# A change to a kernel

A Trainium2 kernel in raw Bass. Each change is traced through the code before it is run; then its result is given, and at the end why.

## The inputs

From the reference program:

~~~python
D_MODEL = 1024
BATCH = 1
SEQ = 256
DEPTH = 2
PLE_DIM = 256
N_EVEN = (DEPTH + 1) // 2
N_ODD = DEPTH // 2
DA_HEADS = 4
DA_HEAD_DIM = 64
DA_V_DIM = 2 * DA_HEAD_DIM
DA_QK_WIDTH = DA_HEADS * 2 * DA_HEAD_DIM
DA_WIDTH = DA_HEADS * DA_V_DIM
ROPE_THETA = 500000.0
ROT_DIM = DA_HEAD_DIM // 4
Q_BLOCK = 128
SC_WIDTH = 512
SC_WIDTH_CONV = 3
EVEN_IN_WIDTH = 3 * DA_QK_WIDTH // 2 * 2 // 2 * 0 + DA_QK_WIDTH * 2 + DA_WIDTH + 3 * SC_WIDTH
GM_WIDTH = D_MODEL
GM_GROUPS = 8
GM_GROUP_CH = GM_WIDTH // GM_GROUPS
GM_CHUNK = 128
D_FF = 2816
N_EXPERTS = 8
TOP_K = 2
MOE_BLOCK = 256
RMS_EPS = 1e-6
LN_EPS = 1e-5
HEAD_DIM = 64
D_MIX = D_MODEL
N_MIXERS = 4
N_GROUP_HEADS = D_MIX // (N_MIXERS * HEAD_DIM)
QB = 128
NEG = -1e30
TINY = 1e-30
BIG = 1e9
SWA_HEADS = N_GROUP_HEADS
SWA_KV_HEADS = 2
SWA_WINDOW = 128
MLA_HEADS = N_GROUP_HEADS
MLA_Q_RANK = 3 * D_MODEL // 16
MLA_KV_RANK = D_MODEL // 8
MLA_NOPE = 64
MLA_ROPE = 32
MLA_V = 64
ROPE_THETA_2 = 10000.0
NSA_CMP_LEN = 32
def setup_inputs(seed=0):
    out = dict(first_inputs(seed))
    for name, value in second_inputs(seed + 1).items():
        if name != "x":
            out[name + "_2"] = value
    return out
def setup_inputs(seed=0):
    import zlib
    import numpy as np
    out = dict(_drawn_inputs(seed))
    spreads = {}
    factors = {'ln_ple': 3.44,
     'c_ln_b': 4.944,
     'norm_mix_g_2': 8.0,
     'norm_mlp_g_2': 4.542,
     'b_ada_2': 2.674,
     'swa_sinks_2': 28.112,
     'mla_q_norm_g_2': 8.0,
     'mla_kv_norm_g_2': 8.0,
     'nsa_cmp_pos_k_2': 8.0,
     'nsa_cmp_pos_v_2': 31.15,
     'nsa_cmp_k_w1_2': 4.334,
     'nsa_cmp_k_w2_2': 4.198,
     'final_norm_g_2': 8.293}
    for name, (base, spread) in spreads.items():
        noise = np.random.default_rng([zlib.crc32(name.encode()), seed]).standard_normal(out[name].shape)
        drawn = base * np.exp(spread * noise) if base else spread * noise
        out[name] = jnp.asarray(drawn.astype(out[name].dtype))
    for name, factor in factors.items():
        out[name] = (out[name] * factor).astype(out[name].dtype)
    return out
~~~

## The kernel

This version passes the check below. Parts that the changes do not touch are left out, as marked.

~~~python
import math
from contextlib import ExitStack
import numpy as np
import concourse.bass as bass
from concourse import mybir
F32 = mybir.dt.float32
F32R = mybir.dt.float32r
I32 = mybir.dt.int32
U32 = mybir.dt.uint32
ALU = mybir.AluOpType
ACT = mybir.ActivationFunctionType
AX = mybir.AxisListType
P = 128
D = 1024
S = 256
KT = D // P
QB = S // P
BANK = 512
# ... lines 19 to 21 left out
PAIRS = 3
MOE_PAIRS = 4
F1 = 2816
NE = 8
# ... lines 26 to 30 left out
LN_EPS = 1e-5
# ... lines 32 to 54 left out
W_MOE = W_COUT + 4
W_PLE1 = W_MOE + 3 * J1 * NE
W_BLK = W_PLE1 + 5
B_IN, B_V, B_SMALL, B_CMP, B_OUT, B_MLP = 0, 3, 9, 10, 12, 16
B_ALL = B_MLP + 2 * J2
SLOTS = W_BLK + 2 * B_ALL
# ... lines 61 to 88 left out
def buffers_of_halves():
    moe = range(2 * W_MOE, 2 * W_PLE1)
    buffer = [(m - moe.start) % MOE_PAIRS if m in moe else m % PAIRS for m in range(2 * SLOTS)]
    held, before = {}, []
# ... lines 93 to 107 left out
def slots_by_expert():
    out = []
    for e in range(NE):
# ... lines 111 to 117 left out
for _n, _w in [("gain", 80), ("subln", 1), ("conv", 12), ("invf", 1), ("bs", 8), ("router", 64),
               ("iota", 8), ("c", 8), ("bada", 64), ("mlag", 6), ("pos", 64), ("nsac", 2 * NCMP), ("ident", P),
# ... lines 120 to 122 left out
    _at += _w
NCOLS = _at
FIRST_COLS = COLS["cmpw2"][0]
# ... lines 126 to 132 stand in the diff
        return [("diff", qb, hg) for hg in range(2) for qb in range(QB)]
    return [(kind, qb, 0) for kind in ("swa", "moba", "nsas", "nsaw", "mla", "nsac") for qb in range(QB)]
def score_bank(block_layer, g, i):
    return 0 if block_layer is None or i <= TAIL else 2 * (g % 2)
def mix_bank(block_layer, g):
    return 6 + g % 2 if block_layer is None else 6
# ... lines 139 to 145 left out
def build(nc, a, out):
    stream, consts, pos, lam_in, ln_rows, w_s, sinks, bada_rows, fin_row, x_in = (
        a[n] for n in ("stream", "consts", "pos", "lam", "ln_rows", "w_s", "sinks", "bada_rows", "fin_row", "x"))
    with ExitStack() as ctx:
# ... lines 150 to 153 left out
        ps = ctx.enter_context(nc.psum_tensor("ps", [P, 8, BANK], F32))
# ... lines 155 to 161 left out
        resid = sb("resid", [P, QB, D])
        xT = sb("xT", [P, KT, S])
        rows = sb("rows", [P, QB, D])
# ... lines 165 to 169 left out
        stat = sb("stat", [P, 16])
# ... lines 171 to 180 left out
        mv = sb("mv", [P, 2, 2])
# ... lines 182 to 189 left out
        gate = sb("gate", [P, QB, NE + 1])
        most = sb("most", [P, 8])
# ... lines 192 to 198 left out
        ident = col("ident")
# ... lines 200 to 205 left out
        v_rows = arena[:, 2048:4096].rearrange("p (b n) -> p b n", b=QB)
# ... lines 207 to 243 left out
        def bank(b, n=1):
            return ps[:, b:b + n, :].rearrange("p b n -> p (b n)")
# ... lines 246 to 259 left out
        root_asked = sem("root_asked")
        root_ready = sem("root_ready")
        rows_scaled = sem("rows_scaled")
# ... lines 263 to 299 left out
        resid_ready = sem("resid_ready")
        act_ready = sem("act_ready")
        hid_ready = sem("hid_ready")
        ple_gated = sem("ple_gated")
        gelu_done = sem("gelu_done")
# ... lines 305 to 316 left out
        class Pass:
            def __init__(self, name, chunk, landed, hi_ready, lo_ready, done, first_slot):
# ... lines 319 to 333 left out
                self.merged = sem(name + "merged")
# ... lines 335 to 359 left out
        moe = Pass("moe_", 0, landed, hi_ready, lo_ready, half_done, W_MOE)
# ... lines 361 to 364 left out
        def merge_bank(e, t):
            return 0 if (e, t) == (NE - 1, 1) else 6
        def overflowing(eng):
            eng.wait_ge(routed, 1)
            return eng.value_load(most_i[0:1, 0:1], min_val=0, max_val=S) > P
# ... lines 370 to 375 left out
        def _(sp):
            sp.dma_start(resid[:, :, :], x_in.rearrange("(b p) n -> p b n", p=P)).then_inc(resid_in, 16)
# ... lines 378 to 385 left out
            with sp.If(overflowing(sp)):
                sp.wait_ge(lo_ready, 2 * W_PLE1)
# ... lines 388 to 393 left out
            for t in range(QB):
                sp.wait_ge(out_ready, t + 1)
                sp.dma_start(out[t * P:(t + 1) * P, :], rows[:, t, :]).then_inc(out_done, 16)
            sp.wait_ge(out_done, 16 * QB)
        @block.tensor
        def _(pe):
# ... lines 400 to 410 left out
                              start=True, stop=True)
            def rowsT(k):
# ... lines 413 to 421 stand in the diff
                for f in range(4):
                    turn(0, f)
# ... lines 424 to 432 stand in the diff
                if k != 4:
                    unsplit[0] = KT * NORM_AT[k]
            def x_tile(k):
                if unsplit[0] is not None:
# ... lines 437 to 675 left out
            def ple(layer, n0):
                row_product(n0, 0)
                pe.wait_ge(ple_split, layer + 1)
# ... lines 679 to 684 left out
            pe.wait_ge(ple_gated, 4)
# ... lines 686 to 771 left out
            def moe_turn(s):
                pe.wait_ge(moe.hid_ready, s + 1)
# ... lines 774 to 776 left out
                last.then_inc(moe.hidT_ready, 1)
            def moe_down(s):
                e, j = s // J1, s % J1
                pe.wait_ge(moe.hidT_lo, s + 1)
# ... lines 781 to 789 left out
            def moe_scatter(e, t):
                if t == 0:
                    pe.wait_ge(moe.selT_kept, e + 1)
                    pe.wait_ge(y_split, 2 * e + 2)
                    if e >= 1:
                        pe.wait_ge(moe.merged, 2 * e)
                elif e < NE - 1:
                    pe.wait_ge(moe.merged, 2 * e + 1)
                for h in range(2):
                    c = slice(h * BANK, (h + 1) * BANK)
                    pick = pickT[:, t * P:(t + 1) * P]
                    pe.matmul(ps[:, merge_bank(e, t) + h, :], pick, y_hi[:, c], start=True, stop=False)
                    last = pe.matmul(ps[:, merge_bank(e, t) + h, :], pick, y_lo[:, c], start=False, stop=True)
                last.then_inc(moe.scattered, 1)
            def moe_step(s):
                e, j = s // J1, s % J1
                n, c0 = up_slot(s), P * (e % 2)
                if j == 0:
                    pe.wait_ge(moe.gathered_lo, 2 * e + 2)
                if s >= 2:
                    pe.wait_ge(moe.hid_ready, s - 1)
# ... lines 811 to 816 left out
                if j == 5:
                    for t in range(QB):
                        last = pe.transpose(ps[:, 3, t * P:(t + 1) * P], sel[:, t, :], ident)
                    last.then_inc(moe.selT_ready, 1)
                if j == 7 and e + 1 < NE:
                    pe.wait_ge(moe.merged, 2 * e)
# ... lines 823 to 832 left out
            def expert(w, turn_, x):
# ... lines 834 to 863 left out
                for j in range(J1 + 1):
                    if j < J1:
                        up(n, j % 2, 0)
                    if j == 1:
                        pe.wait_ge(w.merged, e(1, 1))
# ... lines 869 to 883 left out
                for t in range(QB):
                    for h in range(2):
                        last = pe.matmul(ps[:, (4, 2)[t] + h, :], selT[:, t, :], y_rows[:, h * BANK:(h + 1) * BANK],
                                         start=True, stop=True)
                    last.then_inc(w.scattered, 1)
            gather(moe, 1)
            for s in range(STEPS):
# ... lines 891 to 900 stand in the diff
                n0 = W_BLK + l * B_ALL
                if l == 0:
                    pe.wait_ge(ple_gated, 8)
# ... lines 904 to 1037 left out
        def _(dve):
            steps = [0]
            def link(ins):
                steps[0] += 1
                ins.then_inc(dve_step, 1)
                dve.wait_ge(dve_step, steps[0])
            split_at, split_end = [0], [2 * W_PLE1]
# ... lines 1045 to 1062 left out
            def split_to(m_end):
                for m in range(split_at[0], min(m_end, split_end[0])):
                    if m % 2 == 0:
                        for slot in ada_before(m // 2):
                            fold(slot)
                    dve.wait_ge(hi_ready, m + 1)
                    a = m % 2 * HALF
                    hi, lo = half_buffer(m)
                    q = PLACE["work", m // 2]
                    dve.tensor_tensor(lo, ring[:, q % RING, a:a + HALF], hi.bitcast(F32), ALU.subtract)\
                        .then_inc(lo_ready, 1)
                    split_at[0] = m + 1
# ... lines 1075 to 1081 left out
            def root(src, n, scale, eps):
                dve.tensor_scalar(stat[:, 0:n], src, scale, eps, ALU.mult, ALU.add).then_inc(root_asked, 1)
                roots[0] += 1
                dve.wait_ge(root_ready, roots[0])
            norms = [0]
            def sum_of_squares(k, n):
                dve.wait_ge(squared, sum(SQUARES[:k]) + n)
            def ask_root(k, t):
                if k == 6:
                    sum_of_squares(6, 2 * t + 2)
                    m, q = stat[:, 2 * t:2 * t + 1], stat[:, 2 * t + 1:2 * t + 2]
                    dve.tensor_scalar(m, stat[:, 8 + 2 * t:9 + 2 * t], 1.0 / D, RMS_EPS, ALU.mult, ALU.add)
                    link(dve.tensor_scalar(q, stat[:, 9 + 2 * t:10 + 2 * t], 1.0 / D, None, ALU.mult))
                    ins = dve.scalar_tensor_tensor(out=q, in0=m, scalar=RMS_EPS, in1=q, op0=ALU.mult, op1=ALU.add)
                elif t == 0:
                    if SQUARES[k] == 2:
                        link(dve.tensor_tensor_reduce(out=rows[:, 0, :], in0=resid[:, 0, :], in1=resid[:, 0, :],
                                                      scale=1.0, scalar=0.0, op0=ALU.mult, op1=ALU.add,
                                                      accum_out=stat[:, 8:9]))
                    else:
                        sum_of_squares(k, 1)
                    ins = dve.tensor_scalar(stat[:, 0:1], stat[:, 8:9], 1.0 / D, RMS_EPS, ALU.mult, ALU.add)
                else:
                    sum_of_squares(k, SQUARES[k] - 1)
                    link(dve.tensor_scalar(stat[:, 1:2], stat[:, 9:10], 1.0 / D, RMS_EPS, ALU.mult, ALU.add))
                    sum_of_squares(k, SQUARES[k])
                    ins = dve.scalar_tensor_tensor(out=stat[:, 1:2], in0=stat[:, 10:11], scalar=1.0 / D,
                                                   in1=stat[:, 1:2], op0=ALU.mult, op1=ALU.add)
                ins.then_inc(root_asked, 1)
                roots[0] += 1
                asked[t] = roots[0]
            asked = [0, 0]
            def scale(k, t):
                dve.wait_ge(root_ready, asked[t])
                if k == 10:
                    dve.scalar_tensor_tensor(out=rows[:, t, :], in0=resid[:, t, :], scalar=stat[:, t:t + 1],
                                             in1=ln_g, op0=ALU.mult, op1=ALU.mult).then_inc(out_ready, 1)
                else:
                    r = stat[:, 2 * t + 1:2 * t + 2] if k == 6 else stat[:, t:t + 1]
                    src, dst = (rows, resid) if k == 6 else (resid, rows)
                    if k == 4:
                        dve.wait_ge(moe_gain_in, 16)
                        for c in (slice(0, BANK), slice(BANK, D)):
                            ins = dve.scalar_tensor_tensor(out=rows[:, t, c], in0=resid[:, t, c], scalar=r,
                                                           in1=moe_gain[:, c], op0=ALU.mult, op1=ALU.mult)
                            if (t, c.start) != (0, 0):
                                ins.then_inc(rows_scaled, 1)
                        return
# ... lines 1130 to 1142 stand in the diff
                    between()
                if k == 4:
                    for b in range(4):
                        dve.wait_ge(rowsT_ready, 4 * k + b + 1)
                        dve.tensor_copy(xT[:, 2 * b:2 * b + 2, :].rearrange("p f s -> p (f s)"), ps[:, 4 + b, :])\
                            .then_inc(gained, 1)
                    return
                def modulate(f):
                    dve.wait_ge(rowsT_ready, 4 * k + f // 2 + 1)
                    dve.tensor_scalar(xT[:, f, :], ps[:, 4 + f // 2, (f % 2) * S:(f % 2 + 1) * S], gain[:, f:f + 1],
                                      shift[:, f:f + 1], ALU.mult, ALU.add).then_inc(gained, 1)
                turns = {0: (0, 1), 2: (4,), 3: (5,)} if shift is not None else {}
                for f in range(KT):
                    for ahead_ in turns.get(f, ()):
                        modulate(ahead_)
                    dve.wait_ge(normed_hi, KT * NORM_AT[k] + (f + 1 if shift is not None else f // 2 * 2 + 2))
                    hi = x_hi[:, f, :].bitcast(F32)
                    if shift is not None:
                        if f in OWN_TILES:
                            dve.wait_ge(gained, GAINED_AT[k] + OWN_TILES.index(f) + 1)
                        else:
                            dve.wait_ge(modulated, 4 * (k - 6) + ACT_TILES.index(f) + 1)
                        ins = dve.tensor_tensor(x_lo[:, f, :], xT[:, f, :], hi, ALU.subtract)
                    else:
                        ins = dve.scalar_tensor_tensor(out=x_lo[:, f, :], in0=ps[:, 4 + f // 2, (f % 2) * S:(f % 2 + 1) * S],
                                                       scalar=gain[:, f:f + 1], in1=hi, op0=ALU.mult, op1=ALU.subtract)
                    ins.then_inc(normed, 1)
            def gain(k):
                return col("gain", 8 * k, 8)
            branches = [0]
            def add_branch(k, end, gate=None, first_half=0):
                split_to(2 * end)
                branches[0] += 1
                for t in range(QB):
# ... lines 1177 to 1180 left out
                    src = bank(4 + 2 * t, 2)
                    if gate is not None:
                        link(dve.tensor_tensor(rows[:, t, :], src, gate, ALU.mult))
                        src = rows[:, t, :]
                    soon = gate is None or first_half
                    if t == 0:
# ... lines 1187 to 1200 stand in the diff
                def soften(i):
                    kind, qb, hg = groups[i]
                    g = base + i
                    kw = NCMP if kind == "nsac" else P * (qb + 1)
                    src = bank(score_bank(layer, g, i), 2).rearrange("p (u k) -> p u k", u=4)[:, :, 0:kw]
                    sc = score[:, g % 2, :, 0:kw]
                    m = soft[:, g % 4, 0, :]
                    scale = 96.0 ** -0.5 if kind == "mla" else 0.125
# ... lines 1209 to 1226 left out
                    if kind == "nsac":
                        dve.tensor_scalar(m, m, GUARD, -scale, ALU.max, ALU.mult).then_inc(max_ready, 1)
                    else:
                        dve.tensor_scalar(m, m, -scale, None, ALU.mult).then_inc(max_ready, 1)
                def finish(i):
# ... lines 1232 to 1247 left out
                    dst = rows[:, qb, m0:m0 + 256].rearrange("p (u n) -> p u n", u=4)
                    if kind.startswith("nsa"):
                        b = "csw".index(kind[3])
                        if (kind, qb) == ("nsas", 0):
                            dve.wait_ge(gates_ready, layer + 1)
# ... lines 1253 to 1301 left out
            def keep_gated(t):
                for half in range(2):
                    dve.wait_ge(catT_hi, 2 + 2 * t + half + 1)
                    at = slice(None), slice(4 * half, 4 * half + 4), slice(t * P, (t + 1) * P)
                    dve.tensor_tensor(x_lo[at], ps[:, 2 * t + half, :].rearrange("p (f s) -> p f s", f=4),
                                      x_hi[at].bitcast(F32), ALU.subtract).then_inc(catT_kept, 1)
            def keep_cat(count, before, gain=None):
                for n in range(count):
                    dve.wait_ge(catT_hi, before + n + 1)
                    t, h = (n, 0) if count == 2 else (n // 2, n % 2)
                    at = slice(None), slice(4 * h, 4 * h + 4), slice(t * P, (t + 1) * P)
# ... lines 1313 to 1325 left out
            def scale_columns(l, i):
                dve.wait_ge(ada_taken, 2 * l + i + 1)
                dve.scalar_tensor_tensor(out=modg[:, i, :], in0=ada[:, 16 * i + 8:16 * i + 16], scalar=1.0,
                                         in1=gain(6 + 2 * l + i), op0=ALU.add, op1=ALU.mult).then_inc(modg_ready, 1)
# ... lines 1330 to 1428 left out
            dve.tensor_scalar(stat[:, 0:8], stat[:, 8:16], 1.0 / P, RMS_EPS, ALU.mult, ALU.add).then_inc(root_asked, 1)
            roots[0] += 1
            split_to(reach(2 * (W_BCH + 4) + 1))
            dve.wait_ge(root_ready, roots[0])
# ... lines 1433 to 1448 left out
            norm(1, gain(1), next_half=2 * (W_OUT0 + 4) + 2)
            for j in range(J1):
                hidden(j, lambda j: j + 1, W_FFN0 + swiglu_up(j) + 1, True)
            def split_ple(layer):
                split(h_hi[:, 0, :], h_lo[:, 0, :], col("ple", 2 * S * layer, 2 * S)).then_inc(ple_split, 1)
# ... lines 1454 to 1459 stand in the diff
                branches[0] += 1
                for t in range(QB):
# ... lines 1462 to 1465 left out
                    for half in range(2):
                        c = slice(half * BANK, (half + 1) * BANK)
                        dve.wait_ge(ple_gated, 4 * layer + 2 * t + half + 1)
                        link(dve.tensor_tensor(rows[:, t, c], rows[:, t, c], ps[:, 4 + 2 * t + half, :], ALU.mult))
                        ins = dve.tensor_tensor(resid[:, t, c], resid[:, t, c], rows[:, t, c], ALU.add)
                        ins.then_inc(resid_ready, 1)
# ... lines 1472 to 1480 stand in the diff
                take_columns(0, 1)
# ... lines 1482 to 1487 stand in the diff
                dve.wait_ge(gelu_done, 2 * t + 2)
                for half in range(2):
                    ins = dve.bn_stats(bn[:, t, half, :], v_rows[:, t, half * BANK:(half + 1) * BANK])
# ... lines 1491 to 1504 stand in the diff
                dve.tensor_tensor(v_rows[:, t, :], v_rows[:, t, :], ln_b, ALU.add).then_inc(vn_ready, 1)
            split_to(reach(u0 + 5))
            for t in range(QB):
                for half in range(2):
                    dve.wait_ge(gelu_done, 4 + 2 * t + half + 1)
                    dve.wait_ge(spatial_ready, 2 * t + half + 1)
                    for i in range(4):
                        g = 4 * half + i
                        ins = dve.scalar_tensor_tensor(out=rows[:, t, g * P:(g + 1) * P],
# ... lines 1514 to 1550 left out
            dve.memset(most[:, 0:1], 0.0).then_inc(member_ready, 1)
# ... lines 1552 to 1559 left out
            dve.tensor_tensor(place[:, :, 0:NE], place[:, :, 0:NE], member[:, :, :], ALU.add).then_inc(routed, 1)
            dve.wait_ge(routed, 1)
            def select(w, n):
                rank = col("slot", w.chunk * P, P)
                e = slice(n, n + 1) if isinstance(n, int) else bass.ds(n, 1)
                for t in range(QB):
                    pl = place[:, t, e]
                    ins = dve.tensor_scalar(sel[:, t, :], rank, pl, None, ALU.is_equal)
                    if w is second_pass:
                        ins = dve.tensor_scalar(selg[:, t, :], rank, pl, gate[:, t, e], ALU.is_equal, ALU.mult)
# ... lines 1570 to 1576 left out
            def moe_lo(s):
                dve.wait_ge(moe.hidT_hi, s + 1)
                c = 256 * (s % 2)
                dve.tensor_tensor(h_lo[:, s % 2, 0:256], ps[:, 2, c:c + 256], h_hi[:, s % 2, 0:256].bitcast(F32),
# ... lines 1581 to 1588 stand in the diff
                    dve.wait_ge(moe.y_kept, 2 * e + h + 1)
                    dve.tensor_tensor(y_lo[:, c], ps[:, 4 + h, :], y_hi[:, c].bitcast(F32), ALU.subtract)\
                        .then_inc(y_split, 1)
            def moe_step(s):
                e, j = s // J1, s % J1
                n = up_slot(s)
                if s >= 1:
                    if j == 1 and e >= 1:
                        split_to(reach(2 * n + 1))
                        split_y(e - 1)
# ... lines 1599 to 1601 left out
                        split_to(reach(2 * (n + 1)))
                        moe_lo(s - 1)
                split_to(reach(2 * (n + 2)))
# ... lines 1605 to 1611 stand in the diff
                if j == 8 and e + 1 < NE:
                    take(moe, [2 * e + 3, 2 * e + 4], P * ((e + 1) % 2))
            def more_experts(w):
                select(w, 0)
                take(w, [1, 2])
                dve.memset(most[:, 2:3], 0.0).then_inc(w.merged, 1)
                with dve.Fori(0, NE // 2) as turn:
                    at = [0]
                    for x in range(2):
                        expert(w, turn, x, at)
            def expert(w, turn, x, at):
                def e(per, plus):
                    return turn * (2 * per) + (x * per + plus)
                def ahead(halves):
                    for m in range(at[0], min(x * EH + halves + PAIRS, BODY)):
                        dve.wait_ge(w.hi_ready, turn * BODY + (2 * w.first + m + 1))
                        a = m % 2 * HALF
                        dve.tensor_tensor(w_lo[:, m % PAIRS, :], ring[:, m // 2 % RING, a:a + HALF],
                                          w_hi[:, m % PAIRS, :].bitcast(F32), ALU.subtract).then_inc(w.lo_ready, 1)
# ... lines 1631 to 1651 left out
                for t in range(QB):
                    dve.wait_ge(w.scattered, e(2, t + 1))
                    ins = dve.tensor_tensor(resid[:, t, :], resid[:, t, :], bank((4, 2)[t], 2), ALU.add)
                ins.then_inc(w.merged, 1)
                dve.wait_ge(w.merged, e(1, 2))
            select(moe, 0)
            take(moe, [1, 2])
            for s in range(STEPS):
# ... lines 1660 to 1680 stand in the diff
            ple(1, 6, gain_finals)
            for l in range(2):
                n0 = W_BLK + l * B_ALL
                if l == 0:
                    norm(6, modg[:, 0, :], ada[:, 0:8], next_half=2 * n0 + 1)
                    for t in range(QB):
                        dve.wait_ge(finals_gained, t + 1)
                        dve.tensor_scalar(resid[:, t, :], rows[:, t, :], stat[:, 2 * t:2 * t + 1], None, ALU.mult)
                else:
# ... lines 1690 to 1692 left out
                    norm(8, modg[:, 0, :], ada[:, 0:8], next_half=2 * n0 + 1, before=first_columns)
                job0 = 10 + IN_SLOTS * l
                h0 = 2 * n0
                lat, roots_of = scratch[:, 3 * S:5 * S], scratch[:, 6 * S:8 * S]
# ... lines 1697 to 1777 left out
        def _(act):
            steps = [0]
            def link(ins):
                steps[0] += 1
                ins.then_inc(act_step, 1)
                act.wait_ge(act_step, steps[0])
            split_at, split_end = [0], [2 * W_PLE1]
            def split_to(m_end):
                for m in range(split_at[0], min(m_end, split_end[0])):
                    q, a = PLACE["work", m // 2], m % 2 * HALF
                    act.wait_ge(landed[q % RING], 16 * (q // RING + 1))
                    if BEFORE[m] >= 0:
                        act.wait_ge(half_done, BEFORE[m] + 1)
                    act.activation(half_buffer(m)[0], ring[:, q % RING, a:a + HALF], ACT.Copy).then_inc(hi_ready, 1)
                    split_at[0] = m + 1
            def slots_done(n):
                split_to(reach(2 * n))
# ... lines 1795 to 1800 stand in the diff
                if k == 6:
                    for t in range(QB):
                        act.wait_ge(resid_ready, added + 2 * t + 2)
                        square(resid[:, t, :], scratch[:, t * D:(t + 1) * D], 8 + 2 * t)
                        act.wait_ge(finals_gained, t + 1)
                        act.wait_ge(squared, sum(SQUARES[:k]) + 2 * t + 1)
                        square(rows[:, t, :], scratch[:, t * D:(t + 1) * D], 9 + 2 * t)
                        if t == 0:
                            split_to(splits)
                    return
                if SQUARES[k] == 3:
                    act.wait_ge(resid_ready, added + 2)
                    square(resid[:, 0, :], scratch[:, 0:D], 8)
                if splits is not None:
                    split_to(splits)
                for h in range(2):
                    if k:
# ... lines 1818 to 1824 stand in the diff
                    act.wait_ge(rowsT_ready, 4 * k + f // 2 + 1)
                    return ps[:, 4 + f // 2, (f % 2) * S:(f % 2 + 1) * S]
                def modulate(f):
                    i = (k - 6) % 2
                    act.activation(xT[:, f, :], tile_(f), ACT.Identity, scale=modg[:, i, f:f + 1],
                                   bias=ada[:, 16 * i + f:16 * i + f + 1]).then_inc(modulated, 1)
                if k >= 6:
                    act.wait_ge(modg_ready, k - 5)
                turns = {0: 2, 2: 3, 4: 6, 6: 7}
                for f in range(KT):
                    if k < 6:
                        ins = act.activation(x_hi[:, f, :], tile_(f), ACT.Copy, scale=col("gain", 8 * k + f, 1))
                    else:
                        if f in turns:
                            modulate(turns[f])
                        if f in OWN_TILES:
                            act.wait_ge(gained, GAINED_AT[k] + OWN_TILES.index(f) + 1)
                        else:
# ... lines 1843 to 1848 stand in the diff
            for l in range(2):
                act.dma_start(sink[:, l, :], sinks[l].partition_broadcast(P)).then_inc(params_in, 16)
# ... lines 1851 to 1853 left out
            def keep_tiles(dst, count, n0, first=0):
                for s in range(first, count):
                    slots_done(n0 + s + 1)
                    act.activation(dst[:, 2 * s:2 * s + 2, :].rearrange("p a s -> p (a s)"),
# ... lines 1858 to 1870 left out
            def attention_parts(layer):
                groups = attention_groups(layer)
                base = GROUP_BASE[0 if layer is None else layer + 1]
                def exps(i):
# ... lines 1875 to 1878 left out
                    for u in range(4):
                        o = head_of(kind, u)
                        sc = score[:, g % 2, u, 0:kw]
                        ins = act.activation(sc, sc, ACT.Exp, bias=soft[:, g % 4, 0, u:u + 1],
                                             scale=96.0 ** -0.5 if kind == "mla" else 0.125,
                                             accum_out=soft[:, g % 4, 1, o:o + 1])
                    ins.then_inc(exp_ready, 1)
                def keep(i):
# ... lines 1887 to 1893 left out
                    act.activation(probT[0:kp, g % 2, 0:4 * nkb, :].rearrange("p a b -> p (a b)"),
                                   bank(4, 2)[0:kp, 0:4 * nkb * P], ACT.Copy).then_inc(probT_kept, 1)
# ... lines 1896 to 1902 left out
            def keep_heads(gain):
                for t in range(QB):
                    act.wait_ge(catT_ready, t + 1)
                    act.activation(h_hi[:, :, :].rearrange("p a (b s) -> p (a b) s", b=2)[:, :, t * P:(t + 1) * P],
                                   ps[:, 4 + 2 * t, :].rearrange("p (f s) -> p f s", f=4),
                                   ACT.Copy, scale=gain).then_inc(catT_hi, 1)
            def keep_cat(count, before, gain=None):
                for n in range(count):
                    act.wait_ge(catT_ready, before + n + 1)
                    t, half = (n, 0) if count == 2 else (n // 2, n % 2)
                    act.activation(x_hi[:, 4 * half:4 * half + 4, t * P:(t + 1) * P],
                                   ps[:, 4 + 2 * t + half, :].rearrange("p (f s) -> p f s", f=4),
                                   ACT.Copy, scale=1.0 if gain is None else gain).then_inc(catT_hi, 1)
# ... lines 1916 to 1928 left out
            act.activation(v1.rearrange("p b n -> p (b n)"), bank(0, 2), ACT.Copy).then_inc(vrows_kept, 1)
# ... lines 1930 to 1950 left out
            norm_hi(1, 2 * (W_OUT0 + 4) + PAIRS)
            for j in range(J1):
# ... lines 1953 to 1961 stand in the diff
                    act.activation(grow[:, n // 2, n % 2 * BANK:(n % 2 + 1) * BANK], ps[:, banks[n], :], ACT.Copy)\
                        .then_inc(gates_kept, 1)
            split_to(2 * W_PLE0 + 1)
            norm_hi(2, 2 * W_PLE0 + PAIRS, lambda: keep_gates(0, (0, 1, 2, 3)))
            ple(0)
            split_to(2 * W_CIN + 1)
            norm_hi(3, 2 * W_CIN + PAIRS)
            act.wait_ge(ada_summed, 2)
            act.dma_start(ln_g, ln_rows[0].partition_broadcast(P)).then_inc(ln_in, 16)
            act.dma_start(ln_b, ln_rows[1].partition_broadcast(P)).then_inc(ln_in, 16)
# ... lines 1972 to 1979 stand in the diff
                    act.activation(x_hi[:, 4 * half:4 * half + 4, t * P:(t + 1) * P],
                                   ps[:, 2 * t + half, :].rearrange("p (f s) -> p f s", f=4), ACT.Copy).then_inc(catT_hi, 1)
# ... lines 1982 to 1987 stand in the diff
            split_to(reach(u0 + 5))
            act.wait_ge(u_first, 1)
# ... lines 1990 to 1999 left out
            square_rows(4, 2 * (W_COUT + 4) + PAIRS)
# ... lines 2001 to 2009 left out
            def moe_hi(s):
                act.wait_ge(moe.hidT_ready, s + 1)
                c = 256 * (s % 2)
                act.activation(h_hi[:, s % 2, 0:256], ps[:, 2, c:c + 256], ACT.Copy).then_inc(moe.hidT_hi, 1)
            def keep_y(e):
                slots_done(down_slot(e * J1 + J1 - 1) + 1)
                for h in range(2):
                    act.activation(y_hi[:, h * BANK:(h + 1) * BANK], ps[:, 4 + h, :], ACT.Copy).then_inc(moe.y_kept, 1)
            def moe_step(s):
# ... lines 2019 to 2026 left out
                act.activation(act_rows[:, s % 2, :], ps[:, s % 2, 0:256], ACT.Silu).then_inc(moe.act_ready, 1)
                if j == 5:
                    act.wait_ge(moe.selT_ready, e + 1)
                    act.activation(pickT, ps[:, 3, 0:256], ACT.Copy).then_inc(moe.selT_kept, 1)
                if j == 8 and e + 1 < NE:
                    take(moe, [2 * e + 3, 2 * e + 4], P * ((e + 1) % 2))
            def more_experts(w):
                take(w, [1, 2])
                with act.Fori(0, NE // 2) as turn:
                    at = [0]
                    for x in range(2):
                        expert(w, turn, x, at)
            def expert(w, turn, x, at):
                def e(per, plus):
                    return turn * (2 * per) + (x * per + plus)
                def ahead(halves):
                    for m in range(at[0], min(x * EH + halves + PAIRS, BODY)):
# ... lines 2044 to 2046 left out
                        if m >= PAIRS:
                            act.wait_ge(w.done, turn * BODY + (2 * w.first + m + 1 - PAIRS))
# ... lines 2049 to 2072 left out
                for h in range(2):
                    act.activation(y_rows[:, h * BANK:(h + 1) * BANK], ps[:, 4 + h, :], ACT.Copy)\
                        .then_inc(w.y_kept, 1)
                take(w, [e(2, 3), e(2, 4)])
            take(moe, [1, 2])
            for s in range(STEPS):
# ... lines 2079 to 2091 stand in the diff
                split_to(2 * (n0 + B_IN) + 1)
                norm_hi(6 + 2 * l, 2 * (n0 + B_IN) + PAIRS)
                h0 = 2 * n0
# ... lines 2095 to 2100 left out
                act.activation(v2.rearrange("p b n -> p (b n)"), bank(4, 2), ACT.Copy).then_inc(vrows_kept, 1)
# ... lines 2102 to 2105 left out
                act.activation(gates[:, :, 0:12], ps[:, 7, 0:2 * P].rearrange("p (b n) -> p b n", b=2)[:, :, 96:108],
                               ACT.Sigmoid).then_inc(gates_ready, 1)
                keep_input(n0, 3)
                def keep_queries():
                    act.wait_ge(half_done, h0 + 2 * B_SMALL + 1)
                    act.activation(qm.rearrange("p h s -> p (h s)"), bank(2, 2), ACT.Copy).then_inc(mlaheads_kept, 1)
# ... lines 2112 to 2115 left out
                def keep_values():
                    act.wait_ge(half_done, h0 + 2 * B_SMALL + 2)
                    act.activation(vm.rearrange("p b n -> p (b n)"), bank(2), ACT.Copy).then_inc(mlaheads_kept, 1)
# ... lines 2119 to 2159 left out
        def _(pool):
# ... lines 2161 to 2163 left out
            def root(at, w):
                pool.wait_ge(root_asked, roots[0] + 1)
                pool.tensor_tensor(stat[:, at:at + w], stat[:, at:at + w], neghalf[:, 0:w], ALU.pow)\
                    .then_inc(root_ready, 1)
                roots[0] += 1
            def norm_roots(w=1):
                root(0, w)
                root(w, w)
            norm_roots()
            root(0, 8)
            pool.wait_ge(roped, 1)
            pool.memset(acc_gates, 0.0).then_inc(bias_clear, 1)
            for k in (1, 2, 3):
                norm_roots()
# ... lines 2178 to 2184 stand in the diff
            pool.wait_ge(mixed_kept, GROUP_BASE[1] + 12)
            pool.memset(acc_gates, 0.0).then_inc(bias_clear, 1)
# ... lines 2187 to 2208 left out
        both = np.concatenate([w[:, 256 * j:256 * (j + 1)] for w in (w1, w3)], 1)
        out.append([row_tiles(both[0:512], 4), row_tiles(both[512:1024], 4)])
    return out
def lay_out(i):
# ... lines 2213 to 2237 left out
    for l in range(2):
# ... lines 2239 to 2243 left out
        at = 0
# ... lines 2245 to 2289 left out
    half = 8
# ... lines 2291 to 2368 left out
~~~

## The check

Each version is built for the chip and then run in the instruction-level simulator with its race detector on. The run must end, and the outputs must be finite and agree with the reference within bounds. A version can fail by a data race, a semaphore race, a deadlock, NaN or inf, wrong values, a read of memory that it has not written, or a refusal by the build. The simulator fills memory that was never written with NaN and refuses most reads of bytes that still belong to an earlier tile.

## Change 1, to the kernel above

~~~diff
--- before.py
+++ after.py
@@ -126,7 +126,10 @@
 NORM_AT = {k: i for i, k in enumerate((0, 1, 2, 3, 5, 6, 7, 8, 9))}
 GAINED_AT = {4: 0, 6: 4, 7: 8, 8: 12, 9: 16}
 OWN_TILES, ACT_TILES = (0, 1, 4, 5), (2, 3, 6, 7)
-SQUARES = (2, 3, 3, 3, 3, 2, 4, 3, 3, 3, 3)
+SQUARES = (2, 3, 3, 3, 3, 3, 4, 3, 3, 3, 3)
+RAW = (2, 3, 5)
+SCALED_AT = {k: 3 * i for i, k in enumerate(k for k in range(10) if k not in RAW)}
+ROOTS_AT = {2: 5, 3: 7, 5: 12}
 NORMS = ["mix0", "ffn0", "ple0", "mix1", "ffn1", "ple1", "b0mix", "b0mlp", "b1mix", "b1mlp"]
 def attention_groups(block_layer):
     if block_layer is None:
@@ -413,9 +416,12 @@
                 def turn(t, f):
                     at = ps[:, 4 + f // 2, (f % 2) * S + t * P:(f % 2) * S + (t + 1) * P]
                     c = slice(f * P, (f + 1) * P)
-                    return pe.transpose(at, (resid if k == 6 else rows)[:, t, c], ident)
+                    return pe.transpose(at, (resid if k == 6 or k in RAW else rows)[:, t, c], ident)
                 def scaled(n):
-                    pe.wait_ge(rows_scaled, 3 * k + n)
+                    if k in RAW:
+                        pe.wait_ge(resid_ready, 4 * (k - 1) + 1 + n)
+                    else:
+                        pe.wait_ge(rows_scaled, SCALED_AT[k] + n)
                 if k in (1, 4, 6, 7, 9):
                     keep_warm(18, 2)
                 scaled(1)
@@ -424,9 +430,12 @@
                 scaled(2)
                 for f in range(KT):
                     if f == 4:
+                        if k in RAW:
+                            scaled(3)
                         for late in range(4, KT):
                             turn(0, late)
-                        scaled(3)
+                        if k not in RAW:
+                            scaled(3)
                     last = turn(1, f)
                     if f % 2:
                         last.then_inc(rowsT_ready, 1)
@@ -891,10 +900,13 @@
                 moe_step(s)
             moe_turn(STEPS - 1)
             moe_down(STEPS - 1)
-            for t in range(QB):
-                moe_scatter(NE - 1, t)
             with pe.If(overflowing(pe)):
+                for t in range(QB):
+                    moe_scatter(NE - 1, t)
                 more_experts(second_pass)
+            with pe.Else():
+                for t in range(QB):
+                    moe_scatter(NE - 1, t)
             rowsT(5)
             ple(1, W_PLE1)
             for l in range(2):
@@ -1130,13 +1142,14 @@
                     for c in [slice(0, D)] if t == 0 else [slice(0, BANK), slice(BANK, D)]:
                         dve.tensor_scalar(dst[:, t, c], src[:, t, c], r, None, ALU.mult).then_inc(rows_scaled, 1)
             def norm(k, gain, shift=None, next_half=None, before=None, between=None, early=False):
-                if not early:
+                if not early and k not in RAW:
                     ask_root(k, 1)
                 if before is not None:
                     before()
                 if next_half is not None:
                     split_to(next_half)
-                scale(k, 1)
+                if k not in RAW:
+                    scale(k, 1)
                 if next_half is not None:
                     split_to(next_half + 1)
                 if between is not None:
@@ -1187,14 +1200,18 @@
                         dve.tensor_tensor(resid[:, t, :], resid[:, t, :], src, ALU.add).then_inc(resid_ready, 2)
                         if first_half:
                             split_to(2 * end + first_half)
-                    if t == (0 if soon else 1):
+                    if t == (0 if soon else 1) and k not in RAW:
                         ask_root(k, 0)
                     if t == 1:
                         for h in range(2):
                             c = slice(h * BANK, (h + 1) * BANK)
                             dve.tensor_tensor(resid[:, t, c], resid[:, t, c], src[:, c], ALU.add)\
                                 .then_inc(resid_ready, 1)
-                scale(k, 0)
+                if k not in RAW:
+                    scale(k, 0)
+            def late_roots(k):
+                ask_root(k, 0)
+                ask_root(k, 1)
             def attention_parts(layer):
                 groups = attention_groups(layer)
                 base = GROUP_BASE[0 if layer is None else layer + 1]
@@ -1454,6 +1471,7 @@
             add_branch(2, W_FFN0 + 3 * J1)
             norm(2, gain(2), next_half=2 * W_PLE0 + 1)
             split_ple(0)
+            late_roots(2)
             def ple(layer, k, last=None):
                 n = (W_PLE0, W_PLE1)[layer] + 5
                 split_to(2 * n)
@@ -1472,9 +1490,10 @@
                         if last is not None and half == 1:
                             dve.wait_ge(resid_ready, 4 * (k - 1) + 2 * t + 2)
                             last(t)
-                        if (t, half) == (1, 0):
+                        if (t, half) == (1, 0) and k not in RAW:
                             ask_root(k, 0)
-                scale(k, 0)
+                if k not in RAW:
+                    scale(k, 0)
             ple(0, 3)
             def both_columns():
                 take_columns(0, 0)
@@ -1482,6 +1501,7 @@
             norm(3, gain(3), next_half=2 * W_CIN + 1, between=both_columns)
             for i in range(2):
                 scale_columns(0, i)
+            late_roots(3)
             u0 = 2 * (W_CIN + 4)
             split_to(reach(u0))
             for t in range(QB):
@@ -1491,14 +1511,14 @@
                 link(ins)
                 link(dve.bn_aggr(mv[:, t, :], bn[:, t].rearrange("p a b -> p (a b)")))
                 link(dve.tensor_copy(stat[:, 8 + t:9 + t], mv[:, t, 1:2]))
-            dve.tensor_scalar(stat[:, 0:2], stat[:, 8:10], 1.0, LN_EPS, ALU.mult, ALU.add).then_inc(root_asked, 1)
+            dve.tensor_scalar(stat[:, 4:6], stat[:, 8:10], 1.0, LN_EPS, ALU.mult, ALU.add).then_inc(root_asked, 1)
             roots[0] += 1
             split_to(reach(u0 + 1))
             dve.wait_ge(root_ready, roots[0])
             dve.wait_ge(ln_in, 16 * 3)
             for t in range(QB):
                 split_to(reach(u0 + 2 * t + 1))
-                link(dve.tensor_scalar(v_rows[:, t, :], v_rows[:, t, :], mv[:, t, 0:1], stat[:, t:t + 1],
+                link(dve.tensor_scalar(v_rows[:, t, :], v_rows[:, t, :], mv[:, t, 0:1], stat[:, 4 + t:5 + t],
                                        ALU.subtract, ALU.mult))
                 link(dve.tensor_tensor(v_rows[:, t, :], v_rows[:, t, :], ln_g, ALU.mult))
                 split_to(reach(u0 + 2 * t + 2))
@@ -1581,8 +1601,9 @@
                                   ALU.subtract).then_inc(moe.hidT_lo, 1)
             def moe_merge(e, t):
                 dve.wait_ge(moe.scattered, 2 * e + t + 1)
-                dve.scalar_tensor_tensor(out=resid[:, t, :], in0=bank(merge_bank(e, t), 2), scalar=gate[:, t, e:e + 1],
-                                         in1=resid[:, t, :], op0=ALU.mult, op1=ALU.add).then_inc(moe.merged, 1)
+                return dve.scalar_tensor_tensor(out=resid[:, t, :], in0=bank(merge_bank(e, t), 2),
+                                                scalar=gate[:, t, e:e + 1], in1=resid[:, t, :],
+                                                op0=ALU.mult, op1=ALU.add)
             def split_y(e):
                 for h in range(2):
                     c = slice(h * BANK, (h + 1) * BANK)
@@ -1605,7 +1626,7 @@
                 dve.wait_ge(moe.act_ready, s + 1)
                 dve.tensor_tensor(hid_rows[:, s % 2, :], act_rows[:, s % 2, :], ps[:, s % 2, 256:512], ALU.mult)                    .then_inc(moe.hid_ready, 1)
                 if e >= 1 and j in (2, 3):
-                    moe_merge(e - 1, j - 2)
+                    moe_merge(e - 1, j - 2).then_inc(moe.merged, 1)
                 if j == 6 and e + 1 < NE:
                     dve.wait_ge(moe.selT_ready, e + 1)
                     select(moe, e + 1)
@@ -1660,21 +1681,25 @@
                 moe_step(s)
             split_to(reach(2 * down_slot(STEPS - 1)))
             moe_lo(STEPS - 1)
-            more = overflowing(dve)
             split_to(2 * W_PLE1)
-            split_y(NE - 1)
-            for t in range(QB):
-                moe_merge(NE - 1, t)
-            dve.wait_ge(moe.merged, 2 * NE)
-            with dve.If(more):
+            split_end[0] = 2 * SLOTS
+            with dve.If(overflowing(dve)):
+                split_y(NE - 1)
+                for t in range(QB):
+                    moe_merge(NE - 1, t).then_inc(moe.merged, 1)
+                dve.wait_ge(moe.merged, 2 * NE)
                 more_experts(second_pass)
-            split_end[0] = 2 * SLOTS
-            dve.memset(most[:, 1:2], 0.0).then_inc(resid_ready, 4)
-            dve.wait_ge(resid_ready, 20)
-            ask_root(5, 0)
-            scale(5, 0)
-            norm(5, gain(5), next_half=2 * W_PLE1 + 1)
+                split_to(2 * W_PLE1 + 1)
+                dve.memset(most[:, 1:2], 0.0).then_inc(resid_ready, 4)
+            with dve.Else():
+                split_at[0] = 2 * W_PLE1
+                split_y(NE - 1)
+                split_to(2 * W_PLE1 + 1)
+                for t in range(QB):
+                    moe_merge(NE - 1, t).then_inc(resid_ready, 2)
+            norm(5, gain(5))
             split_ple(1)
+            late_roots(5)
             def gain_finals(t):
                 dve.wait_ge(fin_in, 16)
                 dve.tensor_tensor(rows[:, t, :], resid[:, t, :], ln_g, ALU.mult).then_inc(finals_gained, 1)
@@ -1795,6 +1820,8 @@
                 act.wait_ge(half_done, 2 * n)
             def square(src, junk, n):
                 act.activation(junk, src, ACT.Square, accum_out=stat[:, n:n + 1]).then_inc(squared, 1)
+            def roots_of(k):
+                act.wait_ge(root_ready, ROOTS_AT[k] + 2)
             def square_rows(k, splits=None):
                 added = 4 * (k - 1)
                 halves = [slice(h * BANK, (h + 1) * BANK) for h in range(2)]
@@ -1818,7 +1845,10 @@
                         act.wait_ge(resid_ready, added + 3 + h)
                     square(resid[:, 1, halves[h]], scratch[:, D + h * BANK:D + (h + 1) * BANK], 9 + h)
             def norm_hi(k, splits=None, between=None):
-                square_rows(k, splits)
+                if k not in RAW:
+                    square_rows(k, splits)
+                elif splits is not None:
+                    split_to(splits)
                 if between is not None:
                     between()
                 def tile_(f):
@@ -1843,6 +1873,8 @@
                             act.wait_ge(modulated, 4 * (k - 6) + ACT_TILES.index(f) + 1)
                         ins = act.activation(x_hi[:, f, :], xT[:, f, :], ACT.Copy)
                     ins.then_inc(normed_hi, 1)
+                if k in RAW:
+                    square_rows(k)
             act.dma_start(con[:, 0:FIRST_COLS], consts[:, 0:FIRST_COLS]).then_inc(consts_in, 16)
             act.dma_start(posi[:, :], pos.partition_broadcast(P)).then_inc(params_in, 16)
             act.dma_start(lamv[:, :], lam_in.partition_broadcast(P)).then_inc(params_in, 16)
@@ -1953,9 +1985,10 @@
                 activations(j, W_FFN0 + swiglu_up(j) + 1, ACT.Silu, True)
             def ple(layer):
                 slots_done((W_PLE0, W_PLE1)[layer] + 4)
+                roots_of((2, 5)[layer])
                 for b in range(4):
-                    act.activation(rows[:, b // 2, (b % 2) * BANK:(b % 2 + 1) * BANK], ps[:, b, :], ACT.Sigmoid)\
-                        .then_inc(ple_gated, 1)
+                    act.activation(rows[:, b // 2, (b % 2) * BANK:(b % 2 + 1) * BANK], ps[:, b, :], ACT.Sigmoid,
+                                   scale=stat[:, b // 2:b // 2 + 1]).then_inc(ple_gated, 1)
             def keep_gates(l, banks):
                 for n in range(4):
                     act.wait_ge(gates_summed, 4 * l + n + 1)
@@ -1972,8 +2005,8 @@
             act.dma_start(ws, w_s).then_inc(ln_in, 16)
             def gelu(dst, b0, t):
                 for half in range(2):
-                    act.activation(dst[:, t, half * BANK:(half + 1) * BANK], ps[:, b0 + 2 * t + half, :], ACT.Gelu)\
-                        .then_inc(gelu_done, 1)
+                    act.activation(dst[:, t, half * BANK:(half + 1) * BANK], ps[:, b0 + 2 * t + half, :], ACT.Gelu,
+                                   scale=stat[:, t:t + 1]).then_inc(gelu_done, 1)
             def keep_gated(t):
                 for half in range(2):
                     act.wait_ge(catT_ready, 2 + 2 * t + half + 1)
@@ -1982,6 +2015,7 @@
             u0 = 2 * (W_CIN + 4)
             split_to(reach(u0 - 1))
             act.wait_ge(half_done, u0)
+            roots_of(3)
             gelu(v_rows, 0, 0)
             split_to(reach(u0))
             gelu(v_rows, 0, 1)
@@ -2079,13 +2113,19 @@
                 moe_step(s)
             split_to(reach(2 * down_slot(STEPS - 1)))
             moe_hi(STEPS - 1)
-            more = overflowing(act)
-            keep_y(NE - 1)
-            with act.If(more):
+            split_to(2 * W_PLE1)
+            with act.If(overflowing(act)):
+                keep_y(NE - 1)
                 more_experts(second_pass)
+                split_end[0] = 2 * SLOTS
+                split_to(2 * W_PLE1 + PAIRS)
+            with act.Else():
+                split_at[0], split_end[0] = 2 * W_PLE1, 2 * W_PLE1
+                keep_y(NE - 1)
+                split_end[0] = 2 * SLOTS
+                split_to(2 * W_PLE1 + PAIRS)
             act.dma_start(ln_g, fin_row[0].partition_broadcast(P)).then_inc(fin_in, 16)
-            split_end[0] = 2 * SLOTS
-            norm_hi(5, between=lambda: split_to(2 * W_PLE1 + PAIRS))
+            norm_hi(5)
             ple(1)
             for l in range(2):
                 n0 = W_BLK + l * B_ALL
@@ -2178,7 +2218,7 @@
             pool.wait_ge(ln_in, 16 * 3)
             pool.affine_select(out=ws, in_=ws, pattern=[[0, 8], [1, P]], compare_op=ALU.is_ge, fill=0.0,
                                base=0, channel_multiplier=-1).then_inc(ws_masked, 1)
-            root(0, 2)
+            root(4, 2)
             for k in (4, 5):
                 norm_roots()
             norm_roots(2)
~~~

### Trace

**Step 1. The hunks.**
- Constants: `SQUARES[5]` goes 2 to 3. New `RAW = (2,3,5)`, `SCALED_AT`, `ROOTS_AT`.
- PE `rowsT`: in RAW norms, transposes `resid` and waits on `resid_ready`; `scaled(3)` moves before the late turns.
- PE tail: the last scatter sits in both arms of If/Else.
- DVE `norm`, `add_branch`, `ple`: no roots or scaling for RAW; `late_roots` added.
- DVE LayerNorm root: `stat[:, 4:6]` instead of `0:2`; Pool `root(4, 2)`.
- DVE MoE: `moe_merge` returns its instruction. The last merges increment `moe.merged` in If, `resid_ready` by 2 in Else. Splitting of `2*W_PLE1` moves inside the arms.
- ACT: `roots_of`; squares after the hi tiles; `scale=stat[...]` on Sigmoid and Gelu; If/Else around `keep_y`.

**Step 2. `rows_scaled`.** Non-RAW k are 0,1,4,6,7,8,9, so `SCALED_AT` is 0,3,6,9,12,15,18. A plain norm gives three increments (one for t=0, two for t=1). k=4 gives three too, because `(t, c.start) != (0, 0)` skips one. For k=4, waits are 7,8,9 after 6 earlier increments. The counts agree.

**Step 3. `resid_ready` and PSUM banks, k=2.** Is a bank overwritten before its add has read it? PE waits 4+1+1=6, then 7, then 8. The add for t=0 reads `bank(4, 2)` and gives 2; value 6 covers banks 4 and 5, where `turn(0, 0..3)` writes. `turn(1, 0..3)` also stays in 4 and 5, at value 7. Late turns write banks 6 and 7 for both tokens. `scaled(3)` now precedes them at value 8, after both t=1 halves. The moved wait is exactly what those banks need.

**Step 4. k=3.** `ple(0, 3)` increments once per half: 9,10,11,12, reading banks 4,5,6,7. PE waits 10, 11, 12. Banks 4 and 5 are released at 10, bank 7 at 12.

**Step 5. k=5.** In Else the merges give 18 and 20. `merge_bank(7,0)` is 6 and `merge_bank(7,1)` is 0. PE's wait for 18 admits writes to banks 4 and 5. Their readers are `keep_y` (ACT) and `split_y` (DVE); `split_y` waits `moe.y_kept` and precedes the merge on DVE. Banks 6 and 7 are written after 20. In If the memset adds 4 after the second pass's merged waits. ACT waits 18, 19, 20 in both cases. No bank conflict appears.

**Step 6. Root counting.** Pool increments: k=0 gives 2, `root(0,8)` 3, k=1 5, k=2 7, k=3 9, `root(4,2)` 10, k=4 12, k=5 14. `roots_of` waits 5+2=7, 7+2=9, 12+2=14. DVE asks in the same order, t=0 before t=1. The numbers match.

**Step 7. Can the late roots deadlock?** DVE `late_roots(3)` waits for squares, which ACT issues at the end of `norm_hi(3)`, needing `resid_ready` 12 and hi tiles only. Pool then serves two roots. Its `ln_in` wait comes after those two, and ACT issues these DMAs before `roots_of(3)`. `late_roots(2)` stands after `split_ple(0)`, so PE can proceed. For k=5, ACT squares precede `ple(1)`. There is no cycle.

**Step 8. Square counts.** k=5 now takes the branch `sum_of_squares(k, 1)`, then 2, then 3. `square_rows(5)` issues three squares. Later prefixes use `sum(SQUARES[:k])`, so both sides move together.

**Step 9. `stat` lifetimes.** Columns 0 and 1 must survive until the last Gelu. The LayerNorm root now goes to 4:6, and its consumer reads `stat[:, 4 + t:5 + t]`. The copy into `stat[:, 8 + t:9 + t]` follows `late_roots(3)`, which waited for all three squares. The next square set on columns 8..10, k=3 after k=2, runs after ACT's `roots_of(2)`, hence after DVE's reads.

Does `ask_root(6, 0)` overwrite column 1 while the fourth Sigmoid reads it as scale? It is issued at (t, half) = (1, 0), when only `ple_gated` 7 was awaited. Its first line is `sum_of_squares(6, 2 * t + 2)`; these squares are issued on ACT after all four Sigmoids. The Trainium skill states that ScalarE is strict FIFO, and column 1 is written only after the second such square has completed. This is the narrowest ordering, and it holds.

**Step 10. `resid` lifetimes and arithmetic.** PE and ACT read raw `resid`. The next writer is the `ple` add, after `ple_gated`, which ACT increments after its squares and PE's product. After k=3 the next writer is a later branch. Per-token scale commutes with the per-feature gain and matmul; each consumer has tokens on partitions, and `b // 2` or `t` picks the column. ACTIVATE computes `func(scale * in + bias)` with a `[128,1]` scale permitted, so the operand is legal.

**Step 11. Last merges.** Does anyone in Else need `moe.merged` 16? PE's `moe_scatter(7, 0)` waits 14, supplied by the expert 6 merges through `.then_inc(moe.merged, 1)`. The removed DVE wait for 16 survives in If. The removed `resid_ready` 20 wait guarded DVE's own read; now `resid` is read by DVE only in `ple`, behind ACT and PE waits.

**Step 12. Splitting in the arms.** ACT reaches `2 * W_PLE1` before its If. In Else it resets `split_at` and caps `split_end` for `keep_y`, then splits `PAIRS` halves; the If arm ends at the same Python state. In If the splits follow `more_experts`. Each expert's final `y_rows` copy consumes a finished down product, so weight reads should be over, though the wait lines are left out. DVE ends both arms at `2*W_PLE1 + 1`; `ple(1)` splits the rest. DVE waits `hi_ready`, which ACT supplies after `keep_y`, so no cycle.

**Step 13. Unseen lines.** `split_to` on DVE runs `fold(slot)` for each slot that `ada_before(m // 2)` returns, and both arms call it for m = 2*W_PLE1. If it returned any there and `fold` used `link`, `steps` would count twice while only one arm runs, and the Else arm would hang. `fold` and `ada_before` are left out. The place of `scratch` is also left out; squares now write it while DVE fills `x_lo` and `h_hi`. For `ln_g`, k=6 squares already write `scratch` while `gain_finals` may read it, which argues against overlap there.

**Step 14. Weighing.** No printed line gives a failure. The riskiest new access is the Sigmoid/Gelu read of `stat[:, 0:2]`, closed by `act.wait_ge(root_ready, ROOTS_AT[k] + 2)` on one side and by the squares wait on the other. The residual risk lies in possibly double-emitted folds and the later `scratch` writes. The forecast is a pass.

Verdict before the run: it passes the check (chance of passing: 74 in 100).

### Result

The version passed the check. It also gave the right result on a Trainium2 chip.

## Why change 1 passed

A near version failed with a data race:

~~~text
PsumBankConflict: PSUM bank conflict (core 0): PE WRITE(ps) and the earlier DVE READ(ps) both use PSUM bank 7, partitions 0-31, and nothing orders them: the earlier instruction is DVE instruction #300 and engine PE is only synchronized with DVE instructions through #299.
Prior Instruction I-15765 : DVE TensorTensor out=[dt.float32@resid_set+1536:[[2048, 128], [1, 512]]] in=[dt.float32@resid_set+1536:[[2048, 128], [1, 512]], dt.float32@ps_set+3584:[[4096, 128], [1, 512]]] op=AluOpType.add  update:S[resid_ready]++1
[cut]
~~~

From that version to this one:

~~~diff
--- before.py
+++ after.py
@@ -431,7 +431,10 @@
                 for f in range(KT):
                     if f == 4:
+                        if k in RAW:
+                            scaled(3)
                         for late in range(4, KT):
                             turn(0, late)
-                        scaled(3)
+                        if k not in RAW:
+                            scaled(3)
                     last = turn(1, f)
                     if f % 2:
@@ -2111,12 +2114,14 @@
             split_to(reach(2 * down_slot(STEPS - 1)))
             moe_hi(STEPS - 1)
-            split_end[0] = 2 * SLOTS
+            split_to(2 * W_PLE1)
             with act.If(overflowing(act)):
                 keep_y(NE - 1)
                 more_experts(second_pass)
+                split_end[0] = 2 * SLOTS
                 split_to(2 * W_PLE1 + PAIRS)
             with act.Else():
-                split_at[0] = 2 * W_PLE1
+                split_at[0], split_end[0] = 2 * W_PLE1, 2 * W_PLE1
                 keep_y(NE - 1)
+                split_end[0] = 2 * SLOTS
                 split_to(2 * W_PLE1 + PAIRS)
             act.dma_start(ln_g, fin_row[0].partition_broadcast(P)).then_inc(fin_in, 16)
~~~

In the RAW norms (k = 2, 3, 5) PE transposes raw `resid`, so its waits on `resid_ready` alone must also free the PSUM banks that the residual adds still read. For k=2, `add_branch` reads `bank(4 + 2 * t, 2)`: the t=1 adds read banks 6 and 7 one half at a time, and the second half raises `resid_ready` to 8. The late turns `turn(0, 4..7)` take token 0's data but write `ps[:, 4 + f // 2, ...]`, which is banks 6 and 7. With `scaled(3)` after them, PE had waited only for 7, so nothing ordered its write of bank 7 after the second half's read. The message shows that access: a DVE add on `resid_set+1536` (token 1, second half) reading `ps_set+3584` (7 × 512, bank 7), with PE synchronized one DVE instruction short.

The first hunk puts `scaled(3)` (value 8) before the late turns for k in RAW. The message does not name the norm, but it is k=2: of the RAW norms, only there does a half-wide `tensor_tensor` add read PSUM (`ple` adds from `rows`, and the last MoE merge is a `scalar_tensor_tensor`). The other norms keep the old place: their `rows_scaled` increments come from scalings that `add_branch`, `ple` or `norm` issue after the adds, on DVE's in-order queue.

The second hunk concerns which weight halves ACT splits before and inside the arms; the printed message says nothing of it.

The trace in hindsight. The forecast was right. Step 3 decided it: it found the late turns in banks 6 and 7 and closed them with the wait for 8, the very ordering whose absence failed the near version. Step 4 is incomplete: "Banks 4 and 5 are released at 10, bank 7 at 12" omits bank 6, released at 11. Step 9 is incomplete too: what it says of the k=3 squares after k=2 is true, but it does not check the k=4 squares, the set that next follows `late_roots(3)` and the LayerNorm copy. The simulator pass settles step 13's doubts about doubled `link` counts and `scratch` overlap for the checker, and the chip run gave the right result. Steps 12 and 13 rested partly on left-out lines, as they said.

To carry over. When a PE wait is moved from a semaphore raised after a whole pass to one raised by each half's residual add, check for every PE write which PSUM bank it targets, not only which token's data it reads, and that the awaited count covers the last read of that bank.
